# A change to a kernel

A Trainium2 kernel in Tile. Each change is traced through the code before it is run; then its result is given, and at the end why.

## The inputs

From the reference program:

~~~python
D_MODEL = 1024
BATCH = 1
SEQ = 1024
DEPTH = 2
DEC_BATCH = 8
DEC_SEQ = 4
PAST_LEN = 8192
PAGE_SIZE = 128
N_META = 16
N_EVEN = (DEPTH + 1) // 2
N_ODD = DEPTH // 2
D_SSM = D_MODEL // 2
SSM_GROUP = 16
N_SSM_GROUPS = D_SSM // SSM_GROUP
SSM_STATE = 64
D_SCONV = D_MODEL - D_SSM
SCONV_W = 3
D_IN_EVEN = D_SSM + 3 * D_SCONV
D_CONF = D_MODEL
CONF_W = 31
D_FF = ((8 * D_MODEL // 3 + 127) // 128) * 128
FFN_W = 3
EPS = 1e-6
kernel_name = 'hybrid_s5_shortconv_conformer_convffn_step'
_first_inputs = setup_inputs
_narrow_inputs = setup_inputs
~~~

The reference program's inputs, by name, type and shape:

~~~text
x_prompt: float32 [1, 1024, 1024]
x_sample: float32 [8, 4, 1024]
state_ssm_re: float32 [1, 8, 32, 64]
state_ssm_im: float32 [1, 8, 32, 64]
state_sconv: float32 [1, 8, 2, 512]
state_cconv: float32 [1, 8, 30, 1024]
state_ffn: float32 [2, 8, 2, 2816]
meta_tokens: float32 [16, 1024]
norm_mix: float32 [2, 1024]
norm_ffn: float32 [2, 1024]
norm_final: float32 [1024]
w_in_even: float32 [1, 1024, 2048]
ssm_lam_re: float32 [1, 32, 64]
ssm_lam_im: float32 [1, 32, 64]
ssm_log_dt: float32 [1, 32]
ssm_b_re: float32 [1, 32, 64, 16]
ssm_b_im: float32 [1, 32, 64, 16]
ssm_c_re: float32 [1, 32, 16, 64]
ssm_c_im: float32 [1, 32, 16, 64]
ssm_d: float32 [1, 512]
w_glu: float32 [1, 512, 512]
b_glu: float32 [1, 512]
w_sconv: float32 [1, 3, 512]
w_out_even: float32 [1, 1024, 1024]
w_conf_pw1: float32 [1, 1024, 2048]
b_conf_pw1: float32 [1, 2048]
w_conf_dw: float32 [1, 31, 1024]
conf_ln_g: float32 [1, 1024]
conf_ln_b: float32 [1, 1024]
w_conf_pw2: float32 [1, 1024, 1024]
b_conf_pw2: float32 [1, 1024]
w_ffn_up: float32 [2, 1024, 5632]
w_ffn_conv: float32 [2, 3, 2816]
w_ffn_down: float32 [2, 2816, 1024]
~~~

## The kernel

This version passes the check below.

~~~python
import math
from contextlib import ExitStack
import numpy as np
import concourse.bacc as bacc
import concourse.bass as bass
import concourse.tile as tile
from concourse import mybir
from concourse.bass_utils import run_bass_kernel_spmd
from concourse.masks import make_identity
F32 = mybir.dt.float32
F32R = mybir.dt.float32r
AF = mybir.ActivationFunctionType
ALU = mybir.AluOpType
PSUM = bass.MemoryType.PSUM
DRAM = bass.MemoryType.DRAM
P = 128
D = 1024
KT = D // P
NP_ = 1040
NS = 8
DS = 4
T = NP_ + NS * DS
HT = T // 2
HP1 = NP_ - HT
BLK = ((0, 272), (272, 264))
BOTH = (0, 1)
FF = 2816
FT = FF // P
Q = 8
NC = NP_ // Q
G = 32
GP = G // 2
ST = 64
SI = 16
UC = NC + 2 * NS
YC = NC + NS
APAD = 2 + NP_ + NS * 6
EPS = 1e-6
PI = math.pi
W31 = 30
MUL, ADD, SUB = ALU.mult, ALU.add, ALU.subtract
SPLIT0, SPLIT1 = 5, 5
NSLOT = 65
def build(nc, tc, ctx, a):
    sm = ctx.enter_context(tc.tile_pool(name="sm", bufs=1))
    sl = ctx.enter_context(tc.tile_pool(name="sl", bufs=1))
    wp = ctx.enter_context(tc.tile_pool(name="wp", bufs=3))
    ps = ctx.enter_context(tc.tile_pool(name="ps", bufs=8, space=PSUM))
    dr = ctx.enter_context(tc.tile_pool(name="dr", bufs=1, space=DRAM))
    V, A, PL, PE, SY = nc.vector, nc.scalar, nc.gpsimd, nc.tensor, nc.sync
    def slot(name, shape=None, dt=F32):
        shape = shape or [P, HT]
        assert math.prod(shape[1:]) <= 576
        t = sl.tile([P, 576], dt, tag="s", name=name, bufs=NSLOT)
        v = t[:shape[0], :math.prod(shape[1:])]
        if len(shape) > 2:
            n = " ".join(f"d{i}" for i in range(len(shape) - 1))
            v = v.rearrange(f"p ({n}) -> p {n}", **{f"d{i}": shape[i + 1] for i in range(len(shape) - 2)})
        return v
    def big(name, shape):
        n = math.prod(shape[1:])
        t = sl.tile([P, Q * UC], F32, tag="b", name=name, bufs=4)
        v = t[:shape[0], :n]
        if len(shape) > 2:
            n = " ".join(f"d{i}" for i in range(len(shape) - 1))
            v = v.rearrange(f"p ({n}) -> p {n}", **{f"d{i}": shape[i + 1] for i in range(len(shape) - 2)})
        return v
    def small(name, shape):
        return sm.tile(shape, F32, tag=name, name=name)
    def bank(name):
        return ps.tile([P, 512], F32, tag="ps", name=name)
    def load(name, shape):
        t = small(name, shape)
        SY.dma_start(t, a[name])
        return t
    def tt(o, x, y, op, e=V):
        e.tensor_tensor(o, x, y, op=op)
    def bc_(ap, n, shape):
        return ap.unsqueeze(n).to_broadcast(shape)
    state = dict(n=0, cyc=(V, PL))
    def weight(name, idx):
        raw = wp.tile([P, 1024], F32, tag="raw", name="raw", bufs=2)
        SY.dma_start(raw, a[name][idx])
        h = wp.tile([P, 1024], F32R, tag="wh", name="wh", bufs=3)
        l = wp.tile([P, 1024], F32R, tag="wl", name="wl", bufs=3)
        A.activation(h, raw, AF.Copy)
        e = state["cyc"][state["n"] % len(state["cyc"])]
        state["n"] += 1
        tt(l, raw, h.bitcast(F32), SUB, e)
        return h, l
    def dense(pairs, halves=BOTH):
        banks = {(hf, b): bank("mm") for hf in halves for b in range(2)}
        n = len(pairs)
        for k, (wh, wl, x) in enumerate(pairs):
            for i in range(3):
                for hf in halves:
                    xx = x[hf][1 if i == 1 else 0]
                    for b, (t0, n_) in enumerate(BLK):
                        PE.matmul(banks[hf, b][:, :n_], wl if i == 2 else wh, xx[:, t0:t0 + n_],
                                  start=(k == 0 and i == 0), stop=(k == n - 1 and i == 2))
        return banks
    def wslice(w, k):
        return w[0][:, k * P:(k + 1) * P], w[1][:, k * P:(k + 1) * P]
    def full_k(w, xs, halves=BOTH):
        return dense([wslice(w, k) + (xs[k],) for k in range(KT)], halves)
    def split(src, name, scale=None, eng=V):
        h = slot(name + "h", dt=F32R)
        l = slot(name + "l", dt=F32R)
        if scale is None:
            A.activation(h, src, AF.Copy)
            tt(l, src, h.bitcast(F32), SUB, eng)
        else:
            A.activation(h, src, AF.Copy, scale=scale)
            V.scalar_tensor_tensor(l, src, scale, h.bitcast(F32), op0=MUL, op1=SUB)
        return h, l
    def evac(dst, banks, hf, rs):
        for b, (t0, n) in enumerate(BLK):
            tt(dst[:, t0:t0 + n], banks[hf, b][:, :n], rs[hf][:, t0:t0 + n], MUL)
    ident = small("ident", [P, P])
    make_identity(nc, ident)
    ones = small("ones", [P, P])
    PL.memset(ones, 1.0 / D)
    eps = small("eps", [P, 1])
    PL.memset(eps, EPS)
    hpi = small("hpi", [P, 1])
    PL.memset(hpi, PI / 2)
    gam = load("gam", [P, 5, KT])
    class Norm:
        def __init__(self):
            self.acc = {}
        def add(self, x, hf, eng=PL):
            sq = slot("sq")
            A.activation(sq, x, AF.Square)
            if hf not in self.acc:
                self.acc[hf] = sq
            else:
                tt(self.acc[hf], self.acc[hf], sq, ADD, eng)
        def rstd(self, hf):
            r = slot("rstd")
            for t0, n in BLK:
                b = bank("nrm")
                PE.matmul(b[:, :n], ones, self.acc[hf][:, t0:t0 + n], start=True, stop=True)
                A.activation(r[:, t0:t0 + n], b[:, :n], AF.Sqrt, bias=eps)
                V.reciprocal(r[:, t0:t0 + n], r[:, t0:t0 + n])
            return r
    w0 = weight("w_in", 0)
    xraw = []
    xs = []
    for k in range(KT):
        x = [slot("x"), slot("x")]
        for hf in BOTH:
            SY.dma_start(x[hf], a["x"][:, k, hf * HT:(hf + 1) * HT])
        xs.append([split(x[hf], "xn", gam[:, 0, k:k + 1]) for hf in BOTH])
        xraw.append(x)
    nm = Norm()
    for k in range(KT):
        for hf in BOTH:
            nm.add(xraw[k][hf], hf)
    rstd = [nm.rstd(hf) for hf in BOTH]
    pk = slot("pk", [P, 36, GP])
    npk = [0]
    def carve(n):
        npk[0] += n
        return pk[:, npk[0] - n:npk[0]]
    lpk = carve(3)
    SY.dma_start(lpk, a["lpk"])
    lre, lim, ldt = [lpk[:, i] for i in range(3)]
    bcb, bcc = slot("bcb", [P, 2, GP, SI]), slot("bcc", [P, 2, GP, SI])
    SY.dma_start(bcb, a["bc"][:, 0:2])
    SY.dma_start(bcc, a["bc"][:, 2:4])
    dmat = load("dmat", [32, GP])
    dmask = load("dmask", [32, SI])
    h0 = load("h0", [P, 2, GP, NS])
    dt, are, aim, mag, rho, kk, aab = [carve(1)[:, 0] for _ in range(7)]
    A.activation(dt, ldt, AF.Exp)
    tt(are, lre, dt, MUL)
    tt(aim, lim, dt, MUL)
    A.activation(mag, are, AF.Exp)
    A.activation(rho, are, AF.Exp, scale=float(Q))
    MAGIC = 12582912.0
    V.tensor_scalar(kk, aim, 1.0 / (2 * PI), MAGIC, op0=MUL, op1=ADD)
    V.tensor_scalar(kk, kk, MAGIC, None, op0=SUB)
    c1 = 6.28125
    c2 = float(np.float32(np.round((2 * PI - c1) * 2 ** 20) / 2 ** 20))
    c3 = 2 * PI - c1 - c2
    for c in (c1, c2, c3):
        V.scalar_tensor_tensor(aim, kk, -c, aim, op0=MUL, op1=ADD)
    V.tensor_scalar(aim, aim, 3.1415925, -3.1415925, op0=ALU.min, op1=ALU.max)
    V.scalar_tensor_tensor(aab, aim, -1.0, aim, op0=MUL, op1=ALU.max)
    cs = carve(2)
    A.activation(cs[:, 1], aim, AF.Sin)
    A.activation(cs[:, 0], aab, AF.Sin, bias=hpi, scale=-1.0)
    t1, t2 = carve(4), carve(4)
    pk2 = slot("pk2", [P, 36, GP])
    pw = [pk2[:, 0:9], pk2[:, 9:18]]
    npw = pk2[:, 18:27]
    e2s = slot("e2", [P, 8, 2, GP])
    V.memset(pw[0][:, 0], 1.0)
    V.memset(pw[1][:, 0], 0.0)
    tt(pw[0][:, 1], mag, cs[:, 0], MUL)
    tt(pw[1][:, 1], mag, cs[:, 1], MUL)
    for n in (1, 2, 4):
        br, bi = [bc_(pw[c][:, n], 1, [P, n, GP]) for c in range(2)]
        ar, ai = pw[0][:, 1:1 + n], pw[1][:, 1:1 + n]
        tt(t1[:, :n], ar, br, MUL)
        tt(t2[:, :n], ai, bi, MUL)
        tt(pw[0][:, 1 + n:1 + 2 * n], t1[:, :n], t2[:, :n], SUB)
        tt(t1[:, :n], ar, bi, MUL)
        tt(t2[:, :n], ai, br, MUL)
        tt(pw[1][:, 1 + n:1 + 2 * n], t1[:, :n], t2[:, :n], ADD)
    V.tensor_scalar(npw, pw[1], -1.0, None, op0=MUL)
    def csquare(o, i):
        tt(t1[:, 0:2], i, i, MUL)
        tt(t1[:, 2], t1[:, 0], t1[:, 1], SUB)
        V.scalar_tensor_tensor(t1[:, 3], i[:, 0], 2.0, i[:, 1], op0=MUL, op1=MUL)
        tt(t2[:, 0:2], t1[:, 2:4], t1[:, 2:4], MUL)
        tt(t2[:, 2], t2[:, 0], t2[:, 1], ADD)
        V.tensor_scalar(t2[:, 3], t2[:, 2], -0.5, 1.5, op0=MUL, op1=ADD)
        tt(o, t1[:, 2:4], bc_(t2[:, 3], 1, [P, 2, GP]), MUL)
    cs2, cs4 = carve(2), carve(2)
    csquare(cs2, cs)
    csquare(cs4, cs2)
    csquare(e2s[:, 0], cs4)
    for i in range(1, 8):
        csquare(e2s[:, i], e2s[:, i - 1])
    nre = carve(1)[:, 0]
    V.tensor_scalar(nre, pw[0][:, 1], 1.0, None, op0=SUB)
    nim = pw[1][:, 1]
    tt(t1[:, 0], lre, lre, MUL)
    tt(t1[:, 1], lim, lim, MUL)
    tt(t1[:, 0], t1[:, 0], t1[:, 1], ADD)
    V.reciprocal(t1[:, 0], t1[:, 0])
    ff = carve(2)
    tt(t1[:, 1], nre, lre, MUL)
    tt(t1[:, 2], nim, lim, MUL)
    tt(t1[:, 1], t1[:, 1], t1[:, 2], ADD)
    tt(ff[:, 0], t1[:, 1], t1[:, 0], MUL)
    tt(t1[:, 1], nim, lre, MUL)
    tt(t1[:, 2], nre, lim, MUL)
    tt(t1[:, 1], t1[:, 1], t1[:, 2], SUB)
    tt(ff[:, 1], t1[:, 1], t1[:, 0], MUL)
    bb, bt = slot("bb", [P, 2, GP, SI]), slot("bt", [P, 2, GP, SI])
    fr, fi = [bc_(ff[:, c], 2, [P, GP, SI]) for c in range(2)]
    tt(bt[:, 0], bcb[:, 0], fr, MUL)
    tt(bt[:, 1], bcb[:, 1], fi, MUL)
    tt(bb[:, 0], bt[:, 0], bt[:, 1], SUB)
    tt(bt[:, 0], bcb[:, 1], fr, MUL)
    tt(bt[:, 1], bcb[:, 0], fi, MUL)
    tt(bb[:, 1], bt[:, 0], bt[:, 1], ADD)
    bd = [slot("bd", [P, GP, 2 * SI]) for _ in range(2)]
    for c in range(2):
        PL.memset(bd[c], 0.0)
        for g2 in range(2):
            hp = slice(g2 * ST, (g2 + 1) * ST)
            V.tensor_copy(bd[c][hp, :, g2 * SI:(g2 + 1) * SI], bb[hp, c])
    dm = small("dm", [32, GP, SI])
    tt(dm, bc_(dmat, 2, [32, GP, SI]), bc_(dmask, 1, [32, GP, SI]), MUL)
    pst = small("pst", [P, 2, GP])
    sst = small("sst", [P, 2, GP, NS])
    def s5_const(q):
        g0 = 4 * q
        gs = slice(g0, g0 + 4)
        x1, x2 = slot("x1", [P, 4, 9, SI]), slot("x2", [P, 4, 9, SI])
        vb = [slot("vb", [P, 4, Q, SI]) for _ in range(2)]
        pr, pi = [bc_(pw[c][:, 0:8, gs].rearrange("p n g -> p g n"), 3, [P, 4, Q, SI]) for c in range(2)]
        br, bi = [bc_(bb[:, c, gs], 2, [P, 4, Q, SI]) for c in range(2)]
        y1, y2 = x1[:, :, 0:8], x2[:, :, 0:8]
        tt(y1, pr, br, MUL)
        tt(y2, pi, bi, MUL)
        tt(vb[0], y1, y2, SUB)
        tt(y1, pr, bi, MUL)
        tt(y2, pi, br, MUL)
        tt(vb[1], y1, y2, ADD)
        ws = [slot("ws", [P, 4, P]) for _ in range(2)]
        for c in range(2):
            b = bank("tr")
            for g in range(4):
                PE.transpose(b[:, g * P:(g + 1) * P], vb[c][:, g].rearrange("p r i -> p (r i)"), ident)
            A.activation(ws[c].rearrange("p g m -> p (g m)"), b, AF.Copy)
        oc = [slot("oc", [P, 4, 9, SI]) for _ in range(2)]
        pr, pi, ni = [bc_(t[:, :, gs].rearrange("p n g -> p g n"), 3, [P, 4, 9, SI]) for t in (pw[0], pw[1], npw)]
        cr, ci = [bc_(bcc[:, c, gs], 2, [P, 4, 9, SI]) for c in range(2)]
        tt(x1, pr, cr, MUL)
        tt(x2, pi, ci, MUL)
        tt(oc[0], x1, x2, SUB)
        tt(x1, pr, ci, MUL)
        tt(x2, ni, cr, MUL)
        tt(oc[1], x2, x1, SUB)
        kp = big("kp", [32, 4, 240])
        PL.memset(kp[:, :, 0:112], 0.0)
        b = bank("kt")
        for g in range(4):
            for c in range(2):
                PE.matmul(b[0:32, g * P:(g + 1) * P], bd[c][:, g0 + g],
                          oc[c][:, g, 0:8].rearrange("p n o -> p (n o)"), start=(c == 0), stop=(c == 1))
        V.tensor_copy(kp[:, :, 112:240], b[0:32].rearrange("p (g n) -> p g n", g=4))
        tt(kp[:, :, 112:128], kp[:, :, 112:128], dm[:, gs], ADD)
        tm = big("tm", [P, 8, P])
        for r in range(Q):
            for g2 in range(2):
                SY.dma_start(tm[r * SI:(r + 1) * SI, g2:8:2], kp[g2 * SI:(g2 + 1) * SI, :, SI * r:SI * r + P])
        et = [slot("et", [P, 4, NC]) for _ in range(2)]
        V.memset(et[0][:, :, 0:1], 1.0)
        V.memset(et[1][:, :, 0:1], 0.0)
        n, i = 1, 0
        x1, x2 = [t.rearrange("p a b c -> p a (b c)") for t in (x1, x2)]
        while n < NC:
            m = min(n, NC - n)
            wr, wi = [bc_(e2s[:, i, c, gs], 2, [P, 4, m]) for c in range(2)]
            er, ei = et[0][:, :, 0:m], et[1][:, :, 0:m]
            y1, y2 = x1[:, :, 0:m], x2[:, :, 0:m]
            tt(y1, er, wr, MUL)
            tt(y2, ei, wi, MUL)
            tt(et[0][:, :, n:n + m], y1, y2, SUB)
            tt(y1, er, wi, MUL)
            tt(y2, ei, wr, MUL)
            tt(et[1][:, :, n:n + m], y1, y2, ADD)
            n, i = n + m, i + 1
        return ws, oc, tm, et
    du = [dr.tile([P, Q, UC], F32, tag=f"du{q}", name=f"du{q}") for q in range(4)]
    dy = [dr.tile([P, 8, YC], F32, tag=f"dy{q}", name=f"dy{q}") for q in range(4)]
    db = [dr.tile([P, T], F32, tag=f"db{q}", name=f"db{q}") for q in range(4)]
    def cj(t, hf, b):
        t0, n = BLK[b]
        n = min(n, (HT if hf == 0 else HP1) - t0)
        return t[:, t0:t0 + n].rearrange("p (c j) -> p c j", j=Q), (hf * HT + t0) // Q, n // Q
    def sj(t, o=HP1):
        return t[:, o:o + NS * DS].rearrange("p (s j) -> p s j", j=DS)
    SB = HP1 - BLK[1][0]
    def u_tile(q, w):
        banks = full_k(w, xs)
        up = big("up", [P, Q, UC])
        PL.memset(up[:, 0:4, 0:NS], 0.0)
        PL.memset(up[:, 4:8, NS + NC:], 0.0)
        for hf in BOTH:
            for b in range(2):
                r, c0, n = cj(rstd[hf], hf, b)
                tt(up[:, :, NS + c0:NS + c0 + n].rearrange("p j c -> p c j"),
                   banks[hf, b][:, :n * Q].rearrange("p (c j) -> p c j", j=Q), r, MUL)
        s, rs = sj(banks[1, 1], SB), sj(rstd[1])
        tt(up[:, 4:8, 0:NS].rearrange("p j c -> p c j"), s, rs, MUL)
        tt(up[:, 0:4, NS + NC:].rearrange("p j c -> p c j"), s, rs, MUL)
        SY.dma_start(du[q], up)
        u = big("u", [P, 8, UC])
        for r in range(Q):
            SY.dma_start(u[r * SI:(r + 1) * SI], du[q][:, Q - 1 - r].rearrange("(g i) c -> i g c", i=SI))
        return u
    def s5_main(q, u, cst):
        ws, oc, tm, et = cst
        gs = slice(4 * q, 4 * q + 4)
        s = [slot("ss", [P, 4, YC]) for _ in range(2)]
        for c in range(2):
            for gg in range(2):
                b = bank("s")
                bv = b[:, :2 * YC].rearrange("p (g n) -> p g n", g=2)
                for g in range(2):
                    for g2 in range(2):
                        gp = 2 * gg + g
                        PE.matmul(bv[g2 * ST:(g2 + 1) * ST, g], ws[c][:, gp, g2 * ST:(g2 + 1) * ST],
                                  u[:, 2 * gp + g2, 0:YC], start=True, stop=True)
                A.activation(s[c][:, 2 * gg:2 * gg + 2], bv, AF.Copy)
        sp = [t[:, :, NS:] for t in s]
        x1 = [slot("xa", [P, 4, NC]) for _ in range(2)]
        x2 = [slot("xb", [P, 4, NC]) for _ in range(2)]
        er, ei = et
        tt(x1[0], er, sp[0], MUL)
        tt(x1[1], er, sp[1], MUL)
        tt(x2[0], ei, sp[1], MUL)
        tt(x2[1], ei, sp[0], MUL)
        tt(x1[0], x1[0], x2[0], ADD)
        tt(x1[1], x1[1], x2[1], SUB)
        hp = [slot("hp", [P, 4, YC]) for _ in range(2)]
        for c in range(2):
            for g in range(4):
                V.tensor_tensor_scan(x2[c][:, g], rho[:, 4 * q + g:4 * q + g + 1].to_broadcast([P, NC]),
                                     x1[c][:, g], 0.0, op0=MUL, op1=ADD)
        tt(x1[0], er, x2[0], MUL)
        tt(x1[1], ei, x2[1], MUL)
        tt(hp[0][:, :, 1:1 + NC], x1[0], x1[1], SUB)
        tt(x1[0], er, x2[1], MUL)
        tt(x1[1], ei, x2[0], MUL)
        tt(hp[1][:, :, 1:1 + NC], x1[0], x1[1], ADD)
        for c in range(2):
            PL.memset(hp[c][:, :, 0:1], 0.0)
            PL.tensor_copy(pst[:, c, gs].unsqueeze(2), hp[c][:, :, NC:NC + 1])
            PL.tensor_copy(hp[c][:, :, NC:], h0[:, c, gs])
        p4r, p4i = [bc_(pw[c][:, 4, gs], 2, [P, 4, NS]) for c in range(2)]
        hr, hi = h0[:, 0, gs], h0[:, 1, gs]
        y1, y2 = x1[0][:, :, 0:NS], x1[1][:, :, 0:NS]
        tt(y1, p4r, hr, MUL)
        tt(y2, p4i, hi, MUL)
        tt(y1, y1, y2, SUB)
        tt(sst[:, 0, gs], y1, s[0][:, :, 0:NS], ADD)
        tt(y1, p4r, hi, MUL)
        tt(y2, p4i, hr, MUL)
        tt(y1, y1, y2, ADD)
        tt(sst[:, 1, gs], y1, s[1][:, :, 0:NS], ADD)
        for gg in range(2):
            y = slot("y", [P, 4, YC])
            for g2 in range(2):
                hs = slice(g2 * ST, (g2 + 1) * ST)
                b = bank("y")
                bv = b[:, :2 * YC].rearrange("p (g n) -> p g n", g=2)
                for i in range(2):
                    gp = 2 * gg + i
                    PE.matmul(bv[:, i], tm[:, 2 * gp + g2], u[:, 2 * gp + g2, NS:], start=True, stop=False)
                    for c in range(2):
                        PE.matmul(bv[:, i], oc[c][hs, gp, 1:9].rearrange("p n o -> p (n o)"), hp[c][hs, gp],
                                  start=False, stop=(c == 1))
                A.activation(y[:, g2:4:2], bv, AF.Gelu_apprx_tanh)
            SY.dma_start(dy[q][:, 4 * gg:4 * gg + 4], y)
    def conv3(dst, src, w, n):
        A.activation(dst[:, :n], src[:, 0:n], AF.Copy, scale=w[:, 0:1])
        for k in (1, 2):
            V.scalar_tensor_tensor(dst[:, :n], src[:, k:k + n], w[:, k:k + 1], dst[:, :n], op0=MUL, op1=ADD)
    def s6(t, n):
        return t[:, n:n + 6 * NS].rearrange("p (s j) -> p s j", j=6)
    def last2(t, n):
        return t[:, n - 6:n + 6 * NS].rearrange("p (s j) -> p s j", j=6)[:, :, 4:6]
    scin = load("sconv_in", [P, 4, NS, 2])
    scw = load("w_sconv", [P, 4, 3])
    scout = small("scout", [P, 4, NS + 1, 2])
    def z_tile(i):
        banks = full_k(weight("w_in", 4 + i), xs)
        xb = [slot("xb") for _ in BOTH]
        for hf in BOTH:
            evac(xb[hf], banks, hf, rstd)
        banks = full_k(weight("w_in", 12 + i), xs)
        gc = [slot("gc") for _ in BOTH]
        for hf in BOTH:
            evac(gc[hf], banks, hf, rstd)
        tp = big("tp", [P, APAD])
        PL.memset(tp[:, 0:2], 0.0)
        PL.tensor_copy(s6(tp, 2 + NP_)[:, :, 0:2], scin[:, i])
        tt(tp[:, 2:2 + HT], xb[0], gc[0], MUL)
        tt(tp[:, 2 + HT:2 + NP_], xb[1][:, :HP1], gc[1][:, :HP1], MUL)
        tt(s6(tp, 2 + NP_)[:, :, 2:6], sj(xb[1]), sj(gc[1]), MUL)
        PL.tensor_copy(scout[:, i], last2(tp, 2 + NP_))
        c = big("c", [P, APAD])
        conv3(c, tp, scw[:, i], APAD - 2)
        banks = full_k(weight("w_in", 8 + i), xs)
        gb = [slot("gb") for _ in BOTH]
        for hf in BOTH:
            evac(gb[hf], banks, hf, rstd)
        tt(gb[0], gb[0], c[:, :HT], MUL)
        tt(gb[1][:, :HP1], gb[1][:, :HP1], c[:, HT:NP_], MUL)
        tt(sj(gb[1]), sj(gb[1]), s6(c, 2 + NP_)[:, :, 0:4], MUL)
        for hf in BOTH:
            SY.dma_start(db[i][:, hf * HT:(hf + 1) * HT], gb[hf])
    us, csts = [u_tile(0, w0)], [s5_const(0)]
    for i in range(4):
        if i < 3:
            us.append(u_tile(i + 1, weight("w_in", i + 1)))
        s5_main(i, us[i], csts[i])
        if i < 3:
            csts.append(s5_const(i + 1))
        z_tile(i)
    SY.dma_start(a["o_pst"], pst)
    SY.dma_start(a["o_sst"], sst)
    SY.dma_start(a["o_sconv"], scout)
    ybs = []
    for i in range(4):
        r = []
        for hf in BOTH:
            yb = slot("yb")
            SY.dma_start(yb, db[i][:, hf * HT:(hf + 1) * HT])
            r.append(split(yb, "ybs"))
        ybs.append(r)
    bglu = load("b_glu", [P, 4])
    def views(yt, t, hf):
        c0, n = (0, HT // Q) if hf == 0 else (HT // Q, HP1 // Q)
        r = []
        for jh in range(2):
            o = t[:, :n * Q].rearrange("p (c j) -> p c j", j=Q)[:, :, 4 * jh:4 * jh + 4]
            r.append((yt[jh][:, :, c0:c0 + n].rearrange("p j c -> p c j"), o))
        if hf == 1:
            r.append((yt[0][:, :, NC:].rearrange("p j s -> p s j"), sj(t)))
        return r
    yat, yal = [], []
    for q in range(4):
        yt = []
        for jh in range(2):
            ya = slot("ya", [P, 4, YC])
            for j in range(4):
                jj = 4 * jh + j
                SY.dma_start(ya[:, j], dy[q][jj * SI:(jj + 1) * SI].rearrange("o g c -> g o c"))
            yt.append(ya)
        r = []
        for hf in BOTH:
            h, l = slot("yah", dt=F32R), slot("yal", dt=F32R)
            for src, o in views(yt, h, hf):
                A.activation(o, src, AF.Copy)
            for (src, o), (_, hh) in zip(views(yt, l, hf), views(yt, h, hf)):
                tt(o, src, hh.bitcast(F32), SUB)
            r.append((h, l))
        yat.append(yt)
        yal.append(r)
    yfs = []
    for m2 in range(2):
        w = weight("w_glu", m2)
        for m in range(2):
            mi = 2 * m2 + m
            banks = dense([wslice(w, m * 4 + k) + (yal[k],) for k in range(4)])
            r = []
            for hf in BOTH:
                sg = slot("sg")
                for b, (t0, n) in enumerate(BLK):
                    A.activation(sg[:, t0:t0 + n], banks[hf, b][:, :n], AF.Sigmoid, bias=bglu[:, mi:mi + 1])
                for src, o in views(yat[mi], sg, hf):
                    tt(o, src, o, MUL)
                r.append(split(sg, "yf"))
            yfs.append(r)
    def residual(get_pairs, done, xres, halves=BOTH, bias=None):
        for m in range(KT):
            banks = dense(get_pairs(m), halves)
            for hf in halves:
                x = xres[m][hf]
                for b, (t0, n) in enumerate(BLK):
                    if bias is None:
                        tt(x[:, t0:t0 + n], banks[hf, b][:, :n], x[:, t0:t0 + n], ADD)
                    else:
                        V.scalar_tensor_tensor(x[:, t0:t0 + n], banks[hf, b][:, :n], bias[:, m:m + 1],
                                               x[:, t0:t0 + n], op0=ADD, op1=ADD)
                if done:
                    done(m, x, hf)
    def next_norm(gi):
        nm = Norm()
        xs = [[None, None] for _ in range(KT)]
        def done(m, x, hf):
            xs[m][hf] = split(x, "xn", gam[:, gi, m:m + 1])
            nm.add(x, hf)
        return nm, xs, done
    xres = []
    for m in range(KT):
        r = []
        for hf in BOTH:
            x = slot("xr")
            SY.dma_start(x, a["x"][:, m, hf * HT:(hf + 1) * HT])
            r.append(x)
        xres.append(r)
    nm, xs0, done = next_norm(2)
    kmap = ybs + yfs
    def pairs_out(m):
        w = weight("w_out", m)
        return [wslice(w, k) + (kmap[k],) for k in range(KT)]
    residual(pairs_out, done, xres)
    rs0 = [nm.rstd(hf) for hf in BOTH]
    class FFN:
        def __init__(self, layer, xs, rs):
            self.layer, self.xs, self.rs = layer, xs, rs
            self.fw = sm.tile([P, FT, 3], F32, tag="fw", name="fw")
            SY.dma_start(self.fw, a["w_fconv"][layer])
            self.fin = sm.tile([P, FT, NS, 2], F32, tag="fin", name="fin")
            SY.dma_start(self.fin, a["ffn_in"][layer])
            self.fout = sm.tile([P, FT, NS + 1, 2], F32, tag="fout", name="fout")
            self.carry = sm.tile([P, FT, 2], F32, tag="carry", name="carry")
        def up(self, f, halves):
            rs, fw = self.rs, self.fw[:, f]
            banks = full_k(weight("w_up", (self.layer * FT + f) * 2), self.xs, halves)
            ap = big("ap", [P, APAD])
            first = halves[0] == 0
            if first:
                PL.memset(ap[:, 0:2], 0.0)
            else:
                PL.tensor_copy(ap[:, 0:2], self.carry[:, f])
            o = 2
            for hf in halves:
                for b, (t0, n) in enumerate(BLK):
                    n = min(n, (HT if hf == 0 else HP1) - t0)
                    tt(ap[:, o:o + n], banks[hf, b][:, :n], rs[hf][:, t0:t0 + n], MUL)
                    o += n
            n = o - 2
            if 1 in halves:
                PL.tensor_copy(s6(ap, o)[:, :, 0:2], self.fin[:, f])
                tt(s6(ap, o)[:, :, 2:6], sj(banks[1, 1], SB), sj(rs[1]), MUL)
                PL.tensor_copy(self.fout[:, f], last2(ap, o))
                n = o - 2 + 6 * NS
            else:
                PL.tensor_copy(self.carry[:, f], ap[:, HT:HT + 2])
            c = big("c", [P, APAD])
            conv3(c, ap, fw, n)
            s = {}
            p = 0
            for hf in halves:
                s[hf] = slot("s")
                m = HT if hf == 0 else HP1
                A.activation(s[hf][:, :m], c[:, p:p + m], AF.Silu)
                p += m
                if hf == 1:
                    A.activation(sj(s[1]), s6(c, p + 2)[:, :, 0:4], AF.Silu)
                tt(s[hf], s[hf], rs[hf], MUL, PL)
            banks = full_k(weight("w_up", (self.layer * FT + f) * 2 + 1), self.xs, halves)
            r = {}
            for hf in halves:
                for b, (t0, n) in enumerate(BLK):
                    tt(s[hf][:, t0:t0 + n], banks[hf, b][:, :n], s[hf][:, t0:t0 + n], MUL)
                r[hf] = split(s[hf], "h")
            return r
        def down(self, g, hs, halves, done):
            ws = [weight("w_down", self.layer * FT + 2 * g + i) for i in range(2)]
            residual(lambda m: [wslice(ws[i], m) + (hs[i],) for i in range(2)], done, xres, halves)
        def run(self, groups, halves, done=None):
            hs = [self.up(2 * groups[0], halves), self.up(2 * groups[0] + 1, halves)]
            for i, g in enumerate(groups):
                more = i + 1 < len(groups)
                nxt = [self.up(2 * groups[i + 1], halves)] if more else []
                self.down(g, hs, halves, None if more else done)
                if more:
                    nxt.append(self.up(2 * groups[i + 1] + 1, halves))
                hs = nxt
        def finish(self):
            SY.dma_start(a["o_ffn"][self.layer], self.fout)
    NG = FT // 2
    f0 = FFN(0, xs0, rs0)
    nm1, xs1, done1 = next_norm(1)
    rs1 = [None, None]
    if NG - SPLIT0:
        f0.run(list(range(NG - SPLIT0)), BOTH)
    gl = list(range(NG - SPLIT0, NG))
    f0.run(gl, (0,), done1)
    rs1[0] = nm1.rstd(0)
    bp1 = load("b_pw1", [P, 2, KT])
    cw = load("w_dw", [P, KT, 31])
    lng, lnb = load("ln_g", [P, KT]), load("ln_b", [P, KT])
    bp2 = load("b_pw2", [P, KT])
    vps = [[None, None] for _ in range(KT)]
    vss = [None] * KT
    def pw1(hf):
        for i in range(KT):
            banks = full_k(weight("w_pw1", KT + i), xs1, (hf,))
            sg = slot("sg")
            evac(sg, banks, hf, rs1)
            A.activation(sg, sg, AF.Sigmoid, bias=bp1[:, 1, i:i + 1])
            banks = full_k(weight("w_pw1", i), xs1, (hf,))
            aa = slot("aa")
            evac(aa, banks, hf, rs1)
            n = HT if hf == 0 else HP1
            vp = slot("vp", [P, W31 + n])
            vps[i][hf] = vp
            if hf == 0:
                PL.memset(vp[:, 0:W31], 0.0)
            else:
                PL.tensor_copy(vp[:, 0:W31], vps[i][0][:, HT:HT + W31])
            b = bp1[:, 0, i:i + 1]
            V.scalar_tensor_tensor(vp[:, W31:], aa[:, :n], b, sg[:, :n], op0=ADD, op1=MUL)
            if hf == 1:
                vs = slot("vs", [P, NS, W31 + DS])
                vss[i] = vs
                SY.dma_start(vs[:, :, 0:W31], a["cconv_in"][:, i])
                V.scalar_tensor_tensor(vs[:, :, W31:], sj(aa), b, sj(sg), op0=ADD, op1=MUL)
                SY.dma_start(a["o_cp"][:, i], vp[:, HP1:])
                SY.dma_start(a["o_cs"][:, i], vs[:, :, DS:])
    def conv31(hf):
        cts = []
        n = HT if hf == 0 else HP1
        for i in range(KT):
            c = slot("cv")
            vp = vps[i][hf]
            V.tensor_scalar(c[:, :n], vp[:, 0:n], cw[:, i, 0:1], None, op0=MUL)
            for k in range(1, 31):
                V.scalar_tensor_tensor(c[:, :n], vp[:, k:k + n], cw[:, i, k:k + 1], c[:, :n], op0=MUL, op1=ADD)
            if hf == 1:
                for s0 in (0, 4):
                    win = slot("win", [P, 4, DS, 31])
                    for j in range(DS):
                        tt(win[:, :, j], vss[i][:, s0:s0 + 4, j:j + 31], bc_(cw[:, i], 1, [P, 4, 31]), MUL, PL)
                    V.tensor_reduce(sj(c)[:, s0:s0 + 4], win, axis=mybir.AxisListType.X, op=ADD)
            cts.append(c)
        def mean(ts):
            acc = slot("lacc")
            tt(acc, ts[0], ts[1], ADD, PL)
            for t in ts[2:]:
                tt(acc, acc, t, ADD, PL)
            r = []
            for t0, n in BLK:
                b = bank("mu")
                PE.matmul(b[:, :n], ones, acc[:, t0:t0 + n], start=True, stop=True)
                r.append(b)
            return r
        mu = mean(cts)
        mus = slot("mus")
        for b, (t0, n) in enumerate(BLK):
            A.activation(mus[:, t0:t0 + n], mu[b][:, :n], AF.Copy)
        acc = None
        for i in range(KT):
            tt(cts[i], cts[i], mus, SUB)
            sq = slot("sq")
            A.activation(sq, cts[i], AF.Square)
            if acc is None:
                acc = sq
            else:
                tt(acc, acc, sq, ADD, PL)
        lr = slot("lr")
        for t0, n in BLK:
            b = bank("va")
            PE.matmul(b[:, :n], ones, acc[:, t0:t0 + n], start=True, stop=True)
            A.activation(lr[:, t0:t0 + n], b[:, :n], AF.Sqrt, bias=eps)
            V.reciprocal(lr[:, t0:t0 + n], lr[:, t0:t0 + n])
        r = []
        for i in range(KT):
            tt(cts[i], cts[i], lr, MUL, PL)
            A.activation(cts[i], cts[i], AF.Silu, scale=lng[:, i:i + 1], bias=lnb[:, i:i + 1])
            r.append(split(cts[i], "cs"))
        return r
    def pw2(hf, cs_, done):
        def pairs_pw2(m):
            w = weight("w_pw2", m)
            return [wslice(w, k) + ({hf: cs_[k]},) for k in range(KT)]
        residual(pairs_pw2, done, xres, (hf,), bp2)
    pw1(0)
    f0.run(gl, (1,), done1)
    rs1[1] = nm1.rstd(1)
    f0.finish()
    csA = conv31(0)
    pw1(1)
    nm2, xs2, done2 = next_norm(3)
    pw2(0, csA, done2)
    rs2 = [nm2.rstd(0), None]
    f1 = FFN(1, xs2, rs2)
    gl = list(range(SPLIT1))
    f1.run(gl, (0,))
    csB = conv31(1)
    pw2(1, csB, done2)
    rs2[1] = nm2.rstd(1)
    f1.run(gl, (1,))
    nm4 = Norm()
    f1.run(list(range(SPLIT1, NG)), BOTH, lambda m, x, hf: nm4.add(x, hf))
    f1.finish()
    for hf in BOTH:
        r = nm4.rstd(hf)
        for m in range(KT):
            x = xres[m][hf]
            V.scalar_tensor_tensor(x, x, gam[:, 4, m:m + 1], r, op0=MUL, op1=MUL)
            SY.dma_start(a["o_y"][:, m, hf * HT:(hf + 1) * HT], x)
def tiles(w):
    w = np.asarray(w)
    k, m = w.shape
    return np.ascontiguousarray(w.reshape(k // P, P, m // P, P).transpose(2, 1, 0, 3)).reshape(m // P, P, -1)
def pairs(v):
    v = np.asarray(v)
    v = v.reshape((G // 2, 2 * ST) + v.shape[2:])
    return np.ascontiguousarray(np.moveaxis(v, 1, 0))
_OUTS = {
    "o_y": (P, KT, T), "o_pst": (P, 2, G // 2), "o_sst": (P, 2, G // 2, NS), "o_sconv": (P, 4, NS + 1, 2),
    "o_cp": (P, KT, 30), "o_cs": (P, KT, NS, 30), "o_ffn": (2, P, FT, NS + 1, 2),
}
def layout(i):
    i = {k: np.asarray(v) for k, v in i.items()}
    d = {}
    x = np.concatenate([i["meta_tokens"], i["x_prompt"][0], i["x_sample"].reshape(-1, D)], 0)
    d["x"] = np.ascontiguousarray(x.T.reshape(KT, P, T).transpose(1, 0, 2))
    g = np.stack([i["norm_mix"][0], i["norm_mix"][1], i["norm_ffn"][0], i["norm_ffn"][1], i["norm_final"]])
    d["gam"] = np.ascontiguousarray(g.reshape(5, KT, P).transpose(2, 0, 1))
    d["lpk"] = np.ascontiguousarray(np.stack([
        pairs(i["ssm_lam_re"][0]), pairs(i["ssm_lam_im"][0]),
        pairs(np.repeat(i["ssm_log_dt"][0][:, None], ST, 1))], 1))
    d["bc"] = np.ascontiguousarray(np.stack([
        pairs(i["ssm_b_re"][0]), pairs(i["ssm_b_im"][0]),
        pairs(i["ssm_c_re"][0].transpose(0, 2, 1)), pairs(i["ssm_c_im"][0].transpose(0, 2, 1))], 1))
    d["dmat"] = np.ascontiguousarray(i["ssm_d"][0].reshape(G // 2, 32).T)
    d["dmask"] = np.tile(np.eye(SI, dtype=np.float32), (2, 1))
    d["h0"] = np.ascontiguousarray(np.stack([
        pairs(i["state_ssm_re"][0].transpose(1, 2, 0)), pairs(i["state_ssm_im"][0].transpose(1, 2, 0))], 1))
    d["w_in"] = tiles(i["w_in_even"][0])
    d["sconv_in"] = np.ascontiguousarray(i["state_sconv"][0].reshape(NS, 2, 4, P).transpose(3, 2, 0, 1))
    d["w_sconv"] = np.ascontiguousarray(i["w_sconv"][0].reshape(3, 4, P).transpose(2, 1, 0))
    d["w_glu"] = np.ascontiguousarray(tiles(i["w_glu"][0]).reshape(2, 2, P, 512).transpose(0, 2, 1, 3)).reshape(2, P, 1024)
    d["b_glu"] = np.ascontiguousarray(i["b_glu"][0].reshape(4, P).T)
    wo = i["w_out_even"][0]
    d["w_out"] = tiles(np.concatenate([wo[512:], wo[:512]], 0))
    wu = i["w_ffn_up"].reshape(2, KT, P, 2, FT, P).transpose(0, 4, 3, 2, 1, 5)
    d["w_up"] = np.ascontiguousarray(wu).reshape(2 * FT * 2, P, 1024)
    d["w_down"] = np.ascontiguousarray(i["w_ffn_down"].reshape(2 * FT, P, 1024))
    d["w_fconv"] = np.ascontiguousarray(i["w_ffn_conv"].reshape(2, 3, FT, P).transpose(0, 3, 2, 1))
    d["ffn_in"] = np.ascontiguousarray(i["state_ffn"].reshape(2, NS, 2, FT, P).transpose(0, 4, 3, 1, 2))
    d["w_pw1"] = tiles(i["w_conf_pw1"][0])
    d["b_pw1"] = np.ascontiguousarray(i["b_conf_pw1"][0].reshape(2, KT, P).transpose(2, 0, 1))
    d["w_dw"] = np.ascontiguousarray(i["w_conf_dw"][0].reshape(31, KT, P).transpose(2, 1, 0))
    for n, s in (("ln_g", "conf_ln_g"), ("ln_b", "conf_ln_b"), ("b_pw2", "b_conf_pw2")):
        d[n] = np.ascontiguousarray(i[s][0].reshape(KT, P).T)
    d["w_pw2"] = tiles(i["w_conf_pw2"][0])
    d["cconv_in"] = np.ascontiguousarray(i["state_cconv"][0].reshape(NS, 30, KT, P).transpose(3, 2, 0, 1))
    return d
def kernel(**inputs):
    d = layout(inputs)
    nc = bacc.Bacc("TRN2", target_bir_lowering=False, num_devices=1)
    a = {k: nc.dram_tensor(k, v.shape, mybir.dt.from_np(v.dtype), kind="ExternalInput").ap() for k, v in d.items()}
    for k, s in _OUTS.items():
        a[k] = nc.dram_tensor(k, s, F32, kind="ExternalOutput").ap()
    with tile.TileContext(nc) as tc, ExitStack() as ctx:
        build(nc, tc, ctx, a)
    r = run_bass_kernel_spmd(nc, [d], core_ids=[0]).results[0]
    y = r["o_y"].transpose(1, 0, 2).reshape(D, T).T
    y_p = np.ascontiguousarray(y[16:NP_])[None]
    y_s = np.ascontiguousarray(y[NP_:]).reshape(NS, DS, D)
    ps_ = r["o_pst"].transpose(1, 2, 0).reshape(2, 1, 1, G, ST)
    ss_ = r["o_sst"].transpose(1, 3, 2, 0).reshape(2, 1, NS, G, ST)
    sc = r["o_sconv"].transpose(2, 3, 1, 0).reshape(NS + 1, 2, 512)
    cp = r["o_cp"].transpose(2, 1, 0).reshape(1, 1, 30, D)
    cs = r["o_cs"].transpose(2, 3, 1, 0).reshape(1, NS, 30, D)
    fo = r["o_ffn"].transpose(0, 3, 4, 2, 1).reshape(2, NS + 1, 2, FF)
    c = np.ascontiguousarray
    return (y_p, y_s, c(ps_[0]), c(ps_[1]), c(sc[None, 0:1]), c(cp), c(fo[:, 0:1]),
            c(ss_[0]), c(ss_[1]), c(sc[None, 1:]), c(cs), c(fo[:, 1:]))
~~~

## The check

Each version is built for the chip and then run in the instruction-level simulator with its race detector on. The run must end, and the outputs must be finite and agree with the reference within bounds. A version can fail by a data race, a semaphore race, a deadlock, NaN or inf, wrong values, a read of memory that it has not written, or a refusal by the build. The simulator fills memory that was never written with NaN and refuses most reads of bytes that still belong to an earlier tile. Tile gives a tile its slot at its first write; tiles of one tag take their slots in the order in which the code first writes them, while other ready work may be reordered; a deadlock over slots is found when the kernel is built. The race detector takes semaphore waits and drains, with what follows from them, as order. Queue order serves between TensorE's matmuls and transposes, except in the row-tile case below; on another engine it does not order a compute instruction's write after an earlier compute instruction's read, whatever the distance. It also counts as data races, when nothing orders them, two engines on one PSUM bank and 32-partition quadrant, reads included; two matmuls from different row tiles of one tiling mode into one bank and quadrant; and two Pool instructions in which different Q7 cores both read or both write the same 16 partitions, the cores being counted from each operand's start partition. A wait on an engine's compute instruction covers its earlier compute instructions. Most reads of SBUF or PSUM bytes last written under another tensor's name are refused, padding included.

## Change 1, to the kernel above

~~~diff
--- before.py
+++ after.py
@@ -39,8 +39,10 @@
 PI = math.pi
 W31 = 30
 MUL, ADD, SUB = ALU.mult, ALU.add, ALU.subtract
-SPLIT0, SPLIT1 = 5, 5
-NSLOT = 65
+SPLIT0, SPLIT1 = 16, 16
+NSLOT = 64
+WB = 3
+GS = 4
 def build(nc, tc, ctx, a):
     sm = ctx.enter_context(tc.tile_pool(name="sm", bufs=1))
     sl = ctx.enter_context(tc.tile_pool(name="sl", bufs=1))
@@ -81,8 +83,8 @@
     def weight(name, idx):
         raw = wp.tile([P, 1024], F32, tag="raw", name="raw", bufs=2)
         SY.dma_start(raw, a[name][idx])
-        h = wp.tile([P, 1024], F32R, tag="wh", name="wh", bufs=3)
-        l = wp.tile([P, 1024], F32R, tag="wl", name="wl", bufs=3)
+        h = wp.tile([P, 1024], F32R, tag="wh", name="wh", bufs=WB)
+        l = wp.tile([P, 1024], F32R, tag="wl", name="wl", bufs=WB)
         A.activation(h, raw, AF.Copy)
         e = state["cyc"][state["n"] % len(state["cyc"])]
         state["n"] += 1
@@ -125,6 +127,18 @@
     hpi = small("hpi", [P, 1])
     PL.memset(hpi, PI / 2)
     gam = load("gam", [P, 5, KT])
+    def tick():
+        for f in state.get("fill", ()):
+            f[2] += f[1]
+            while f[2] >= 1:
+                f[2] -= 1
+                next(f[0], None)
+    def fill(*gens):
+        state["fill"] = [[g, r, 0.0] for g, r in gens]
+    def drain():
+        for f in state.pop("fill", ()):
+            for _ in f[0]:
+                pass
     class Norm:
         def __init__(self):
             self.acc = {}
@@ -144,18 +158,18 @@
                 V.reciprocal(r[:, t0:t0 + n], r[:, t0:t0 + n])
             return r
     w0 = weight("w_in", 0)
+    xs = []
+    nm = Norm()
     xraw = []
-    xs = []
     for k in range(KT):
-        x = [slot("x"), slot("x")]
-        for hf in BOTH:
-            SY.dma_start(x[hf], a["x"][:, k, hf * HT:(hf + 1) * HT])
-        xs.append([split(x[hf], "xn", gam[:, 0, k:k + 1]) for hf in BOTH])
-        xraw.append(x)
-    nm = Norm()
+        xh = [slot("x") for _ in BOTH]
+        for hf in BOTH:
+            A.dma_start(xh[hf], a["x"][:, k, hf * HT:(hf + 1) * HT])
+        xs.append([split(xh[hf], "xn", gam[:, 0, k:k + 1]) for hf in BOTH])
+        xraw.append(xh)
     for k in range(KT):
         for hf in BOTH:
-            nm.add(xraw[k][hf], hf)
+            nm.add(xraw[k][hf], hf, (V, PL)[hf])
     rstd = [nm.rstd(hf) for hf in BOTH]
     pk = slot("pk", [P, 36, GP])
     npk = [0]
@@ -523,6 +537,7 @@
                                                x[:, t0:t0 + n], op0=ADD, op1=ADD)
                 if done:
                     done(m, x, hf)
+            tick()
     def next_norm(gi):
         nm = Norm()
         xs = [[None, None] for _ in range(KT)]
@@ -579,6 +594,7 @@
                 PL.tensor_copy(self.carry[:, f], ap[:, HT:HT + 2])
             c = big("c", [P, APAD])
             conv3(c, ap, fw, n)
+            tick()
             s = {}
             p = 0
             for hf in halves:
@@ -595,28 +611,29 @@
                 for b, (t0, n) in enumerate(BLK):
                     tt(s[hf][:, t0:t0 + n], banks[hf, b][:, :n], s[hf][:, t0:t0 + n], MUL)
                 r[hf] = split(s[hf], "h")
+            tick()
             return r
-        def down(self, g, hs, halves, done):
-            ws = [weight("w_down", self.layer * FT + 2 * g + i) for i in range(2)]
-            residual(lambda m: [wslice(ws[i], m) + (hs[i],) for i in range(2)], done, xres, halves)
+        def down(self, fs, hs, halves, done):
+            ws = [weight("w_down", self.layer * FT + f) for f in fs]
+            residual(lambda m: [wslice(w, m) + (h,) for w, h in zip(ws, hs)], done, xres, halves)
         def run(self, groups, halves, done=None):
-            hs = [self.up(2 * groups[0], halves), self.up(2 * groups[0] + 1, halves)]
-            for i, g in enumerate(groups):
+            hs = [self.up(f, halves) for f in groups[0]]
+            for i, fs in enumerate(groups):
                 more = i + 1 < len(groups)
-                nxt = [self.up(2 * groups[i + 1], halves)] if more else []
-                self.down(g, hs, halves, None if more else done)
+                nxt = [self.up(groups[i + 1][0], halves)] if more else []
+                self.down(fs, hs, halves, None if more else done)
                 if more:
-                    nxt.append(self.up(2 * groups[i + 1] + 1, halves))
+                    nxt += [self.up(f, halves) for f in groups[i + 1][1:]]
                 hs = nxt
         def finish(self):
             SY.dma_start(a["o_ffn"][self.layer], self.fout)
-    NG = FT // 2
+    def grp(lo, hi, n):
+        return [list(range(f, f + n)) for f in range(lo, hi, n)]
     f0 = FFN(0, xs0, rs0)
     nm1, xs1, done1 = next_norm(1)
     rs1 = [None, None]
-    if NG - SPLIT0:
-        f0.run(list(range(NG - SPLIT0)), BOTH)
-    gl = list(range(NG - SPLIT0, NG))
+    f0.run(grp(0, FT - SPLIT0, 2), BOTH)
+    gl = grp(FT - SPLIT0, FT, GS)
     f0.run(gl, (0,), done1)
     rs1[0] = nm1.rstd(0)
     bp1 = load("b_pw1", [P, 2, KT])
@@ -625,6 +642,7 @@
     bp2 = load("b_pw2", [P, KT])
     vps = [[None, None] for _ in range(KT)]
     vss = [None] * KT
+    vcar = small("vcar", [P, KT, W31])
     def pw1(hf):
         for i in range(KT):
             banks = full_k(weight("w_pw1", KT + i), xs1, (hf,))
@@ -640,32 +658,52 @@
             if hf == 0:
                 PL.memset(vp[:, 0:W31], 0.0)
             else:
-                PL.tensor_copy(vp[:, 0:W31], vps[i][0][:, HT:HT + W31])
+                PL.tensor_copy(vp[:, 0:W31], vcar[:, i])
             b = bp1[:, 0, i:i + 1]
             V.scalar_tensor_tensor(vp[:, W31:], aa[:, :n], b, sg[:, :n], op0=ADD, op1=MUL)
-            if hf == 1:
-                vs = slot("vs", [P, NS, W31 + DS])
-                vss[i] = vs
+            if hf == 0:
+                PL.tensor_copy(vcar[:, i], vp[:, HT:])
+            else:
+                if i % 2 == 0:
+                    vss[i:i + 2] = [v for v in [slot("vs", [P, 2, NS, W31 + DS])] for _ in range(2)]
+                vs = vss[i] = vss[i][:, i % 2]
                 SY.dma_start(vs[:, :, 0:W31], a["cconv_in"][:, i])
                 V.scalar_tensor_tensor(vs[:, :, W31:], sj(aa), b, sj(sg), op0=ADD, op1=MUL)
                 SY.dma_start(a["o_cp"][:, i], vp[:, HP1:])
                 SY.dma_start(a["o_cs"][:, i], vs[:, :, DS:])
-    def conv31(hf):
-        cts = []
+    def conv_tile(i, hf, cts, on_pool):
+        c = slot("cv")
+        cts[i] = c
         n = HT if hf == 0 else HP1
-        for i in range(KT):
-            c = slot("cv")
-            vp = vps[i][hf]
-            V.tensor_scalar(c[:, :n], vp[:, 0:n], cw[:, i, 0:1], None, op0=MUL)
-            for k in range(1, 31):
-                V.scalar_tensor_tensor(c[:, :n], vp[:, k:k + n], cw[:, i, k:k + 1], c[:, :n], op0=MUL, op1=ADD)
-            if hf == 1:
-                for s0 in (0, 4):
-                    win = slot("win", [P, 4, DS, 31])
-                    for j in range(DS):
-                        tt(win[:, :, j], vss[i][:, s0:s0 + 4, j:j + 31], bc_(cw[:, i], 1, [P, 4, 31]), MUL, PL)
-                    V.tensor_reduce(sj(c)[:, s0:s0 + 4], win, axis=mybir.AxisListType.X, op=ADD)
-            cts.append(c)
+        vp = vps[i][hf]
+        for k in range(31):
+            w = cw[:, i, k:k + 1]
+            if on_pool:
+                t = c if k == 0 else slot("cp")
+                A.activation(t[:, :n], vp[:, k:k + n], AF.Copy, scale=w)
+                if k:
+                    tt(c[:, :n], c[:, :n], t[:, :n], ADD, PL)
+            elif k == 0:
+                V.tensor_scalar(c[:, :n], vp[:, 0:n], w, None, op0=MUL)
+            else:
+                V.scalar_tensor_tensor(c[:, :n], vp[:, k:k + n], w, c[:, :n], op0=MUL, op1=ADD)
+            yield
+        if hf == 1:
+            for s0 in (0, 4):
+                win = slot("win", [P, 4, DS, 31])
+                for j in range(DS):
+                    tt(win[:, :, j], vss[i][:, s0:s0 + 4, j:j + 31], bc_(cw[:, i], 1, [P, 4, 31]), MUL,
+                       V if on_pool else PL)
+                V.tensor_reduce(sj(c)[:, s0:s0 + 4], win, axis=mybir.AxisListType.X, op=ADD)
+            yield
+    def conv31(hf, out):
+        cts = [None] * KT
+        own = ((0, 1, 3, 4, 6), (2, 5, 7))
+        def chain(on_pool):
+            for i in own[on_pool]:
+                yield from conv_tile(i, hf, cts, on_pool)
+        return cts, chain(0), chain(1)
+    def lnorm(cts, out):
         def mean(ts):
             acc = slot("lacc")
             tt(acc, ts[0], ts[1], ADD, PL)
@@ -690,41 +728,53 @@
                 acc = sq
             else:
                 tt(acc, acc, sq, ADD, PL)
+            yield
         lr = slot("lr")
         for t0, n in BLK:
             b = bank("va")
             PE.matmul(b[:, :n], ones, acc[:, t0:t0 + n], start=True, stop=True)
             A.activation(lr[:, t0:t0 + n], b[:, :n], AF.Sqrt, bias=eps)
             V.reciprocal(lr[:, t0:t0 + n], lr[:, t0:t0 + n])
-        r = []
         for i in range(KT):
             tt(cts[i], cts[i], lr, MUL, PL)
             A.activation(cts[i], cts[i], AF.Silu, scale=lng[:, i:i + 1], bias=lnb[:, i:i + 1])
-            r.append(split(cts[i], "cs"))
-        return r
-    def pw2(hf, cs_, done):
+            out.append(cts[i])
+            yield
+    def pw2(hf, ct, done):
+        cs = [split(c, "cs") for c in ct]
         def pairs_pw2(m):
             w = weight("w_pw2", m)
-            return [wslice(w, k) + ({hf: cs_[k]},) for k in range(KT)]
+            return [wslice(w, k) + ({hf: cs[k]},) for k in range(KT)]
         residual(pairs_pw2, done, xres, (hf,), bp2)
     pw1(0)
+    csA, csB = [], []
+    def convs(hf, out, ticks):
+        cts, gv, gp = conv31(hf, out)
+        def both():
+            yield from gv
+            for _ in gp:
+                pass
+            yield from lnorm(cts, out)
+        fill((both(), 180 / ticks), (gp, 100 / ticks))
+    convs(0, csA, SPLIT0 * 8)
     f0.run(gl, (1,), done1)
     rs1[1] = nm1.rstd(1)
     f0.finish()
-    csA = conv31(0)
+    drain()
     pw1(1)
     nm2, xs2, done2 = next_norm(3)
     pw2(0, csA, done2)
     rs2 = [nm2.rstd(0), None]
     f1 = FFN(1, xs2, rs2)
-    gl = list(range(SPLIT1))
+    gl = grp(0, SPLIT1, GS)
+    convs(1, csB, SPLIT1 * 8)
     f1.run(gl, (0,))
-    csB = conv31(1)
+    drain()
     pw2(1, csB, done2)
     rs2[1] = nm2.rstd(1)
     f1.run(gl, (1,))
     nm4 = Norm()
-    f1.run(list(range(SPLIT1, NG)), BOTH, lambda m, x, hf: nm4.add(x, hf))
+    f1.run(grp(SPLIT1, FT, 2), BOTH, lambda m, x, hf: nm4.add(x, hf))
     f1.finish()
     for hf in BOTH:
         r = nm4.rstd(hf)
~~~

### Trace

1. The diff in its own order.
- Constants: `SPLIT0, SPLIT1 = 16, 16`, `NSLOT = 64` (tag "s", was 65), new `WB = 3`, `GS = 4`.
- `weight`: tags "wh" and "wl" take `bufs=WB`; "raw" stays at 2.
- `tick`, `fill`, `drain`: trace-time generators kept in `state["fill"]`.
- Input loop: x loaded by `A.dma_start`; `nm.add` uses V for half 0, PL for half 1.
- `residual` and `up`: calls of `tick()`.
- `down` and `run`: groups become lists of FF tiles `fs`; `down` loads one weight per member.
- `grp`: `f0.run` and `f1.run` get groups of 2 (BOTH) or `GS` (single half).
- `pw1`: new tile `vcar` [P,8,30]; `vs` slots paired as [P,2,NS,34].
- `conv_tile`, `conv31`, `lnorm`: the convolution becomes generators, some tiles on Pool with products from ScalarE.
- `pw2` splits `ct` itself; the tail calls `convs` before the runs.

2. Constants and space. "wh" and "wl" keep 3 buffers, since `WB = 3`. Tag "s" loses 576·4 = 2304 bytes per partition, and `vcar` adds 8·30·4 = 960 bytes. The sum shrinks, so space is no new concern.

3. Does the input loop fit 64 slots? Each k takes 2 "x" and 4 "xn" slots, so after 8 trips 16 + 32 = 48 are held. The first `sq` is slot 49. Each `x` has its last read in its Square and then returns. It fits. `A.dma_start(xh[hf], ...)` is a plain fp32 copy from the scalar queue; the Trainium skill's DMA page gives plain copies to SP or ACT. `nm.add(..., (V, PL)[hf])` touches a different accumulator per half, all in SBUF, legal for both engines.

4. Generators at trace time. `fill` stores `[g, r, 0.0]`; `tick` advances f[0] by the whole part. `both()` runs `gv`, then exhausts `gp`, then `lnorm`. `gp` is also advanced by its own entry; calls never nest, and an exhausted generator is absorbed by `next(f[0], None)`. When `lnorm` starts, all eight `cts` entries are set, as `own` covers 0,1,3,4,6 and 2,5,7. `drain()` finishes whatever is left before `pw2` reads `csA`. Is `out` complete then? `out.append(cts[i])` runs 8 times inside `lnorm`. Closed.

5. `vcar` and `vs`. For hf = 0, `vp` has width 30 + 536 = 566, and `vp[:, HT:]` is columns 536..565, 30 wide, matching `vcar[:, i]`. It is written by Pool before `pw1(1)` reads it. For `vs`, 2·8·34 = 544 ≤ 576. At even i both entries hold the shared tile; `vss[i] = vss[i][:, i % 2]` narrows one, and at odd i the entry is still the whole tile. Indices are right.

6. Group lists. FT = 22. `grp(0, FT - SPLIT0, 2)` is [0,1], [2,3], [4,5] with BOTH. `gl = grp(6, 22, 4)` is [6..9], [10..13], [14..17], [18..21], run with halves (0,). `run` computes `hs` for four tiles, then `nxt` one more, then `self.down(fs, hs, ...)`. Slots for h and l: 4·2 + 2 = 10 per single half, no more than two tiles of both halves plus one more used (8 + 4 = 12).

7. How many weights live in `down`? `ws = [weight("w_down", self.layer * FT + f) for f in fs]` makes one "wh" and one "wl" tile per member. For groups of 2 that is 2 of 3 buffers. For [6,7,8,9] it is 4 of 3. Is the fourth able to wait for one of the first three?

8. Who frees ws[0]? `residual(lambda m: [wslice(w, m) + (h,) ...])` runs m = 0..7, and `wslice(w, m)` takes columns m·128..m·128+127 of every weight. So ws[0], ws[1] and ws[2] each have their last reader in the matmuls of m = 7. The fourth h is first written by `A.activation(h, raw, AF.Copy)`, which needs one of those three slots. Weights of the earlier `up` calls precede these three in the tag and can all be released; they do not help, because the three slots then belong to ws[0..2].

9. Could TensorE reach m = 7 without ws[3]? Other ready work may be reordered, so the k = 0..2 matmuls of later m may go ahead of the blocked k = 3 matmuls of m = 0. Each m takes `bank("mm")` for one half and two blocks: 2 banks. The "ps" tag has 8 banks, so at most m = 0, 1, 2, 3 hold banks together. m = 4 needs a bank of some earlier m released.

10. When is a bank of m = 0 released? After its reader `tt(x[:, t0:t0 + n], banks[hf, b][:, :n], x[...], ADD)`. That read depends on every matmul into the bank, including those of k = 3, whose operands are `wslice(ws[3], 0)`. The same holds for m = 1, 2, 3. Therefore no bank among the eight returns before ws[3] is written, and m = 4 never starts.

11. The cycle: ws[3] waits for a "wh" slot; that slot waits for the m = 7 matmuls of ws[0..2]; those wait for banks; the banks wait for the evacuations of m = 0..3; those wait for k = 3, which reads ws[3]. Tag "wl" has the same cycle. Could banks in use by something else relax it? Others only take from the eight, so no. Could a bank other than "ps" be used? `dense` takes all its banks from `bank("mm")`. The cycle does not depend on schedule.

12. Is this reached in the code? `f0.run(gl, (0,), done1)` calls `down([6,7,8,9], ...)` on its first trip; nothing branches around it. `f0.run(gl, (1,))` and `f1.run(gl, ...)` with `grp(0, 16, 4)` repeat it. Earlier phases keep at most two down weights per group, so this is the first weight-tag shortage.

13. Remaining places. `conv_tile` on Pool: `A.activation(t, vp, Copy, scale=w)` has a [P,1] fp32 scale, legal; `tt(..., ADD, PL)` reads and writes SBUF only, so no PSUM operand reaches Pool. For hf = 1, n = 504 and the sample columns 504..535 of `c` are written by the reduce before `lnorm` reads the whole width. `A.activation(mus, mu[b])` reads PSUM from ScalarE, legal. No line there gives a refusal while tracing, so the instruction list reaches the scheduler.

14. Weighing. No illegal operand, unwritten read or bad index was found that would stop the build before scheduling. The shortage of weight buffers is certain on every schedule: four weights must coexist across all eight m, three buffers exist, and the eight PSUM banks cover only four m. The forecast is a deadlock over slots, found at build time in the first single-half `down` of layer 0.

Verdict before the run: it deadlocks (chance of passing: 3 in 100).

### Result

The version deadlocked.

~~~text
DeadlockException: Deadlock detected!
Tile fw_16339 (needed by I-16340, InstDMACopy from kernel.py::567) is waiting for a slot of tag 'fw' (without tag= or offset=, a tile's tag is its name) of pool 'sm' (bufs=1); all of that tag's slots are held by fw_4670.
Tile fin_16341 (needed by I-16342, InstDMACopy from kernel.py::569) is waiting for a slot of tag 'fin' (without tag= or offset=, a tile's tag is its name) of pool 'sm' (bufs=1); all of that tag's slots are held by fin_4672.
Tile wh_7614 (needed by I-7616, InstActivation from kernel.py::88) is waiting for a slot of tag 'wh' (without tag= or offset=, a tile's tag is its name) of pool 'wp' (bufs=3); all of that tag's slots are held by wh_7596, wh_7602, wh_7608.
Tile raw_7910 (needed by I-7911, InstDMACopy from kernel.py::85) is waiting for a slot of tag 'raw' (without tag= or offset=, a tile's tag is its name) of pool 'wp' (bufs=2); all of that tag's slots are held by raw_7612, raw_7842.
Tile mm_7730 (needed by I-7732, InstMatmult from kernel.py::101) is waiting for a slot of tag 'ps' of pool 'ps' (bufs=8); all of that tag's slots are held by mm_7618, mm_7619, mm_7646, mm_7647, mm_7674, mm_7675, mm_7702, mm_7703.
If the tiles on a line above must be live at the same time, raise bufs= for their tag or give some of them another tag.
  line 840, in kernel: with tile.TileContext(nc) as tc, ExitStack() as ctx:
~~~

## Trying a fix

Steps 7 to 12 found this: wh_7614 is ws[3], the holders wh_7596, wh_7602 and wh_7608 are ws[0..2], and the eight mm holders are the banks of m = 0..3. A repair supplies a fourth "wh" and "wl" buffer, paid for in tag "s".

~~~diff
--- before.py
+++ after.py
@@ -41,6 +41,6 @@
 MUL, ADD, SUB = ALU.mult, ALU.add, ALU.subtract
 SPLIT0, SPLIT1 = 16, 16
-NSLOT = 64
-WB = 3
+NSLOT = 61
+WB = 4
 GS = 4
 def build(nc, tc, ctx, a):
~~~

Four buffers hold all of ws. They add 8192 bytes per partition; three fewer slots return 6912. The total is 64 bytes below the kernel that passed, counting vcar. The risk is tag "s": single-half runs with both halves of xs live count 50 + 8 + 3 = 61. Where two-half groups or done count more, the down or output matmuls need no new slot and free some. Undercounted liveness or a hidden race remains possible. Chance of passing: 84 in 100.

The patched version passed the check.

The run confirms that four buffers each for "wh" and "wl", with 61 slots in tag "s", build and pass in the simulator; the patched version was not run on a chip. It does not test the two edits apart, so the need for exactly 61 slots is not proven. The patch cures the fault for the check and keeps the groups of four. It gives up three slots of tag "s".

## Why change 1 failed

The rule, named by the message, is that a tile waits until its tag has a free slot. Four weights of one group that feed every output tile therefore need four slots, or enough banks to reach the last output tile without the fourth weight. The kernel before the change had the same weight buffers and banks, but two weights per group protected these lines.

On a chip. The build stops while the instructions are being ordered, so no program exists and nothing reaches a chip.

The trace in hindsight. The forecast was right. Steps 7 to 11 decided it, and the message bears them out. Step 11's remark on `wl` is not shown by the message, which lists `wh` alone; the fourth `l` reads the fourth `h` and so cannot be written first. The first run could not test in the simulator what steps 5 and 13 say about the reads of `vcar` and of the sample columns of `c`, because the build stopped earlier. The patched version keeps those lines and passes. Step 3's slot count is borne out too: the input loop holds with 61 slots, fewer than the 64 it was counted against.

To carry over. When a change enlarges a group of weights that all feed every output tile, compare the group size with the tag's buffers, and then check whether the PSUM banks let the loop reach the last output tile without the missing weight.
